# A change to a kernel

A Trainium2 kernel in raw Bass. Each change is traced through the code before it is run; then its result is given, and at the end why.

## The inputs

From the reference program:

~~~python
D_MODEL = 1024
BATCH = 1
SEQ = 256
DEPTH = 2
DN_HEADS = 8
DN_HEAD_DIM = 128
DN_WIDTH = DN_HEADS * DN_HEAD_DIM
DN_CONV = 4
DN_CHUNK = 64
SWA_Q_HEADS = 16
SWA_KV_HEADS = 2
SWA_HEAD_DIM = 64
SWA_GROUP = SWA_Q_HEADS // SWA_KV_HEADS
SWA_WIDTH = SWA_Q_HEADS * SWA_HEAD_DIM
SWA_KV_WIDTH = SWA_KV_HEADS * SWA_HEAD_DIM
WINDOW = 128
SWA_BLOCK = 128
ROPE_THETA = 500000.0
ROPE_DIM = SWA_HEAD_DIM // 4
D_FF = 2816
FFN_CONV = 3
EPS = 1e-6
IN_SIZES = (3 * DN_WIDTH, DN_WIDTH, DN_HEADS, DN_HEADS, SWA_WIDTH, SWA_KV_WIDTH, SWA_KV_WIDTH, D_MODEL, D_MODEL)
IN_TOTAL = 4 * DN_WIDTH + 2 * DN_HEADS + SWA_WIDTH + 2 * SWA_KV_WIDTH + 2 * D_MODEL
ATT_HEADS = 8
ATT_HEAD_DIM = 64
ATT_WIDTH = ATT_HEADS * ATT_HEAD_DIM
IDX_HEADS = 4
IDX_DIM = 64
TOPK_MAX = 256
Q_BLOCK = 128
M_HEADS = 4
M_HEAD_DIM = 128
M_WIDTH = M_HEADS * M_HEAD_DIM
CHUNK = 128
CONV_K = 4
ROPE_THETA_2 = 10000.0
_drawn_inputs = setup_inputs
def setup_inputs(seed=0):
    out = dict(first_inputs(seed))
    for name, value in second_inputs(seed + 1).items():
        if name != "x":
            out[name + "_2"] = value
    return out
def setup_inputs(seed=0):
    import zlib
    import numpy as np
    out = dict(_drawn_inputs(seed))
    spreads = {}
    factors = {'norm_mix': 2.865,
     'dn_norm': 3.683,
     'swa_q_norm': 8.0,
     'swa_k_norm': 8.0,
     'ffn_conv_b': 3.102,
     'ffn1_norm_2': 4.249,
     'mix_norm_2': 2.928,
     'conv_b_2': 25.696,
     'q_norm_2': 8.0,
     'k_norm_2': 8.0,
     'm_norm_2': 6.422,
     'ffn2_norm_2': 6.161}
    for name, (base, spread) in spreads.items():
        noise = np.random.default_rng([zlib.crc32(name.encode()), seed]).standard_normal(out[name].shape)
        drawn = base * np.exp(spread * noise) if base else spread * noise
        out[name] = jnp.asarray(drawn.astype(out[name].dtype))
    for name, factor in factors.items():
        out[name] = (out[name] * factor).astype(out[name].dtype)
    return out
~~~

## The kernel

This version passes the check below. Parts that the changes do not touch are left out, as marked.

~~~python
from contextlib import ExitStack
import numpy as np
import concourse.bass as bass
from concourse import mybir
F32 = mybir.dt.float32
I32 = mybir.dt.int32
F32R = mybir.dt.float32r
ALU = mybir.AluOpType
ACT = mybir.ActivationFunctionType
AXX = mybir.AxisListType.X
P = 128
T = 256
D = 1024
KT = D // P
LAYERS = 2
DFF = 2816
FT = DFF // P
FP = FT // 2
# ... lines 19 to 22 left out
NS = 3
# ... lines 24 to 35 left out
C_ALL = C_COL + 8
# ... lines 37 to 43 left out
    for at, half in ((C_PERM1, 8), (C_PERM2, 32)):
# ... lines 45 to 71 left out
VA = dict(b_ada=0, norm_mix=48, norm_ffn=56, dn_norm=64, swa_q_norm=65, swa_k_norm=66)
VB = dict(dn_conv=0)
VC = dict(ffn_conv=0, ffn_conv_b=66)
# ... lines 75 to 80 stand in the diff
        for i in range(FP + 1):
# ... lines 82 to 97 stand in the diff
        out.append(("s2", l, 0))
        for kind, n in (("aq", 2), ("qi", 1), ("qk", 4), ("vm", 2), ("om", 2), ("out", 4)):
            out.extend((kind, l, i) for i in range(n))
# ... lines 101 to 109 stand in the diff
        if key[0] == "ada":
            n_ada += 1
            M_OF.append(("modulated", n_ada))
        else:
            M[key] = n_m
            n_m += 1
            if key[0] in WHOLE:
                M_OF.append(("multiplied", n_m))
            else:
# ... lines 119 to 125 stand in the diff
        bank = [ctx.enter_context(nc.psum_tensor(f"bank{i}", [P, 512], F32)) for i in range(8)]
        L, B = bank[0:2], bank[2:8]
        LV = [b[:, :].rearrange("p (m t) -> p m t", m=2) for b in L]
        K = sb("constants", P, C_ALL)
# ... lines 130 to 132 left out
        vcol = sb("vcol", P, 8, P)
        heads = sb("heads", P, R_ALL)
        nea = sb("nea", P, 16)
        ccol = sb("ccol", P, KT)
        modc = sb("modc", P, 48)
        scol = sb("scol", P, 16)
# ... lines 139 to 149 left out
        gbb = sb("gbb", P, KT, T)
        swq = sb("swq", P, KT, T)
# ... lines 152 to 157 stand in the diff
            if len(shape) == 2:
                return v.rearrange("p (a b) -> p a b", a=shape[0])
            if len(shape) == 3:
                return v.rearrange("p (a b c) -> p a b c", a=shape[0], b=shape[1])
            return v
        qkv = ar(0, 24, T)
        QM, LL, LO = ar(6144, 4, 4, P), ar(8192, 4, 4, P), ar(10240, 4, 4, P)
        Y, YT, W = ar(12288, 4, 4, P), ar(14336, 4, 4, P), ar(16384, 4, 4, P)
# ... lines 166 to 168 left out
        CV, RV = ar(10240, 2, 512), ar(11264, 2, 512)
# ... lines 170 to 172 left out
        h_low = rounded("h_low", 12288, KT, T)
        WH = [rounded(f"weights_high{i}", 14336 + 4096 * i, KT, T) for i in range(2)]
# ... lines 175 to 181 stand in the diff
        PT = ar(3072, 2, 384)
        atT = ar(12288, KT, T)
        FA, FB = ar(4096, 2, 512), ar(5120, 2, 512)
# ... lines 185 to 191 left out
        IX, IW, IM = zf[:, 0:384], zf[:, 384:768], zf[:, 768:1152]
        IT = zf[:, 1152:1920].rearrange("p (a b) -> p a b", a=2)
        rowst = ar(0, 8, P)
        xin = ar(1024, 2, D)
        crow, hrow = ar(3072, P), ar(3200, P)
# ... lines 197 to 202 left out
        def k(at, n=P):
# ... lines 204 to 206 left out
        ident, ones = k(C_IDENT), k(C_ONES)
        def vc(tile, l, row):
            return vcol[:, VT[tile, l], row:row + 1]
        VT = {(t_, l): (3 * l + t_ if t_ < 3 else 6 + l) for t_ in range(4) for l in range(LAYERS)}
        def bcast(v, n):
            return v.unsqueeze(2).to_broadcast([P, v.shape[1], n])
        def over(v, n):
            return v.unsqueeze(1).to_broadcast([P, n, v.shape[1]])
        def sem(name):
            return ctx.enter_context(nc.semaphore(name))
        inputs_landed = sem("inputs_landed")
        output_stored = sem("output_stored")
        chunk_multiplied = sem("chunk_multiplied")
        start_transposed = sem("start_transposed")
        norm_sum = sem("norm_sum")
        mod_summed = sem("mod_summed")
# ... lines 223 to 242 left out
        m_nums = sem("m_nums")
        m_turned = sem("m_turned")
# ... lines 245 to 250 stand in the diff
        conv_done = sem("conv_done")
        chunk_modulated = sem("chunk_modulated")
        chunk_split = sem("chunk_split")
# ... lines 254 to 272 left out
        x_done = sem("x_done")
# ... lines 274 to 290 left out
        head_factor = sem("head_factor")
# ... lines 292 to 307 left out
        head_normed = sem("head_normed")
# ... lines 309 to 312 left out
        w_landed = [ctx.enter_context(nc.semaphore(f"weights_landed{i}")) for i in range(NS)]
# ... lines 314 to 317 left out
        for n, l, c in xs:
            X0[n, l] = total_x
            x_steps.append([total_x + (u + 1) * c // 4 for u in range(4)])
# ... lines 321 to 326 stand in the diff
                return conv_done, 12 * l + i + 1
            if kind == "qk":
                return conv_done, 24 + 4 * l + i + 1
            if kind in ("swq", "z", "ga", "gb", "aq", "qi", "vm", "om"):
                return in_copied, INC[key]
            if kind in ("dno", "swo"):
                return merged, 8 * l + 4 * (kind == "swo") + i + 1
            if kind == "wo":
                return x_done, X0["wo", l] + 2 * i + 2
            if kind == "out":
                return x_done, X0["out", l] + i + 1
            if kind == "ua":
                return fconv_done, FP * l + i + 1
            fi = {"ul": l, "g1": 2 + 2 * l, "u1": 2 + 2 * l, "g2": 3 + 2 * l, "u2": 3 + 2 * l}[kind]
            if kind[0] == "g":
                return ffn_act, FP * fi + i + 1
            return hidden_ready, FP * fi + i + 1
        INC, n_inc = {}, 0
        for key in chunks:
# ... lines 346 to 348 left out
        by_turn = {r: key for key, r in R.items()}
        block = ctx.enter_context(nc.Block())
        def slot(q):
            return ring[q % NS]
        wname = dict(ua="w_up", ul="w_up", g1="ffn1_w_gate_2", u1="ffn1_w_up_2", g2="ffn2_w_gate_2", u2="ffn2_w_up_2",
                     ud="w_down", d1="ffn1_w_down_2", d2="ffn2_w_down_2", ada="w_ada", dno="w_dn_out", swo="w_swa_out",
                     wo="w_o", out="w_out_2")
        wcol = dict(qkv=0, z=3072, swq=4112, ga=5392, gb=6416, ul=DFF)
# ... lines 357 to 363 stand in the diff
            total[q % NS] += 16 * (len(S1_COLS) if kind == "s1" else len(S2_COLS) if kind == "s2" else 1)
            landed[q] = total[q % NS]
        @block.sync
        def _(sp):
            n_in = [0]
# ... lines 369 to 377 stand in the diff
                    for name, r0 in rows.items():
# ... lines 379 to 392 left out
                        load(rowst[r0:r0 + src.shape[0], VT[tile, l], :], src)
# ... lines 394 to 428 stand in the diff
        @block.tensor
        def _(pe):
            mm, tr = nc.tensor.matmul, nc.tensor.transpose
            cnt = dict(rs=0, rp=0, sc=0, pt=0, pv=0, lot=0)
            def arrive(key):
                q = Q[key]
                pe.wait_ge(w_landed[q % NS], landed[q])
                if key in R and R[key] >= 2:
                    pe.wait_ge(*release(by_turn[R[key] - 2]))
                return slot(q)[:, 0:2 * D].rearrange("p (t n) -> p t n", t=KT)
            def linear3(key, high, low, norm=None):
                n = SI[key]
                wh, wl = WH[n % 2], WL[n % 2]
                pe.wait_ge(chunk_split, n + 1)
# ... lines 443 to 463 left out
            def sum_squares(ni):
                for t in range(KT):
                    if t % 2 == 0:
                        pe.wait_ge(squares_ready, 4 * ni + t // 2 + 1)
                    last = mm(B[4][:, 0:T], ones, tmp[:, t, :], start=(t == 0), stop=(t == KT - 1))
                last.then_inc(norm_sum, 1)
# ... lines 470 to 548 left out
            def ffn(ka, kb, kc, l, ni, fi):
                for i in range(FP + 1):
# ... lines 551 to 556 stand in the diff
                n = SI[kc, l, i]
                pe.wait_ge(chunk_split, n + 1)
                pe.wait_ge(hidden_ready, FP * fi + i + 1)
                wh, wl = (w[n % 2][:, :, :].rearrange("p a b -> p (a b)") for w in (WH, WL))
                for t in range(2):
                    for m in range(KT):
                        o = B[m // 2][:, (m % 2) * T:(m % 2) * T + T]
                        cols = slice(t * D + m * P, t * D + (m + 1) * P)
                        high, low = hidH[:, i % 3, t * T:(t + 1) * T], hidL[:, i % 3, t * T:(t + 1) * T]
                        mm(o, wh[:, cols], high, start=(i == 0 and t == 0 and m % 2 == 0), stop=False, skip_group_check=True)
# ... lines 567 to 577 stand in the diff
            for u, b in enumerate((B[3], B[4], B[5], L[0])):
                for m in range(2):
                    for tt in range(2):
# ... lines 581 to 599 stand in the diff
                        pe.wait_ge(head_squared, n + 1)
# ... lines 601 to 606 stand in the diff
                rope([swq[:, 2 * j:2 * j + 2, :] for j in range(4)] + [kd[:, :, :]], [True] * 5, C_PERM1)
                pe.wait_ge(rope_added, cnt["rp"])
                pe.wait_ge(head_normed, 8 * l + 8)
# ... lines 610 to 698 left out
                for i in range(4):
                    pe.wait_ge(out_squared, 4 * l + i + 1)
                    if i >= 2:
                        pe.wait_ge(out_factor, 4 * l + i - 1)
# ... lines 703 to 708 stand in the diff
                for i in range(4):
# ... lines 710 to 795 left out
        def _(dve):
            v = nc.vector
            count = [0]
            def then(*ins):
                for i in ins:
                    i.then_inc(v_chain, 1)
                count[0] += len(ins)
                dve.wait_ge(v_chain, count[0])
            B5v = B[5][:, :].rearrange("p (c n) -> p c n", c=2)
            made = [0]
            def split(upto):
                while made[0] < min(upto, len(SPLIT)):
                    n = made[0]
                    q = Q[SPLIT[n]]
                    dve.wait_ge(chunk_rounded, n + 1)
                    raw = slot(q)[:, 0:2 * D].rearrange("p (t n) -> p t n", t=KT)
                    v.tensor_tensor(WL[n % 2][:, :, :], raw, WH[n % 2][:, :, :].bitcast(F32), ALU.subtract).then_inc(chunk_split, 1)
                    made[0] += 1
            def modulate(l, i):
# ... lines 815 to 821 stand in the diff
                    if t < KT - 1:
# ... lines 823 to 828 stand in the diff
                for t in range(KT):
                    v.scalar_tensor_tensor(out=(tmp if biased else h)[:, t, :], in0=x[:, t, :], scalar=cols(t), in1=rinv[:, :],
# ... lines 831 to 834 left out
            def conv(key, n, taps, cols, bias):
                dve.wait_ge(chunk_multiplied, M[key] + 1)
# ... lines 837 to 839 left out
                dst = CV[:, n % 2, :].rearrange("p (m t) -> p m t", m=2)
                causal_taps(ps, dst, taps, cols, bias, conv_done)
            def causal_taps(ps, dst, taps, cols, bias, signal):
# ... lines 843 to 845 left out
                for s in range(1, taps):
                    ins = [v.scalar_tensor_tensor(out=dst[:, m, s:T], in0=ps[:, m, 0:T - s], scalar=cols(taps - 1 - s, m),
# ... lines 848 to 917 left out
            def hidden(key, fi, i, act, ahead):
                dve.wait_ge(chunk_multiplied, M[key] + 1)
                if i >= 2:
                    dve.wait_ge(hidden_ready, FP * fi + i - 1)
                v.tensor_tensor(HT[:, i % 2, :], act, L[R[key] % 2][:, :], ALU.mult).then_inc(hid_whole, 1)
                split(ahead)
                dve.wait_ge(hid_rounded, FP * fi + i + 1)
                v.tensor_tensor(hidL[:, i % 3, :], HT[:, i % 2, :], hidH[:, i % 3, :].bitcast(F32), ALU.subtract).then_inc(hidden_ready, 1)
            def gated_ffn(ka, kb, kc, l, fi, name):
                for i in range(FP):
                    split(SI[ka, l, i] + 2)
                    split(SI[kb, l, i] + 2)
                    dve.wait_ge(ffn_act, FP * fi + i + 1)
                    hidden((kb, l, i), fi, i, FA[:, i % 2, :], SI[kb, l, i] + (3 if i else 2))
                split(SI[kc, l, FP - 1] + 2)
                dve.wait_ge(chunk_multiplied, M[kc, l, FP - 1] + 1)
                for m in range(4):
# ... lines 935 to 940 stand in the diff
            ins = []
# ... lines 942 to 975 stand in the diff
                then(v.tensor_tensor(sm2(1, 8), B5v[:, :, 128:136], over(heads[:, R_DTB + 8 * l:R_DTB + 8 * l + 8], 2), ALU.add))
                v.scalar_tensor_tensor(out=sm(2), in0=sm(1), scalar=-1.0, in1=sm(1), op0=ALU.mult, op1=ALU.min).then_inc(d_x, 1)
                vb = VT[1, l]
                for i in range(12):
                    split(SI["qkv", l, i] + 2)
                    conv(("qkv", l, i), 12 * l + i, 4, lambda tap, m: vcol[:, vb, 24 * tap + 2 * i + m:24 * tap + 2 * i + m + 1], None)
                dve.wait_ge(d_e, l + 1)
                then(v.scalar_tensor_tensor(out=sm(3), in0=sm(1), scalar=0.0, in1=sm(3), op0=ALU.max, op1=ALU.add),
# ... lines 984 to 990 stand in the diff
                v.scalar_tensor_tensor(out=sm(7), in0=sm(4), scalar=-1.0, in1=sm(6), op0=ALU.mult, op1=ALU.mult).then_inc(d_coef, 1)
                rope([(swq[:, 2 * j:2 * j + 2, :], vc(0, l, VA["swa_q_norm"]), 2) for j in range(4)]
# ... lines 993 to 996 left out
                def exponents(g):
# ... lines 998 to 1003 left out
                    ins = [v.tensor_tensor(t1, gb_, bcast(gcc[:, c, h0:h0 + 4], P), ALU.subtract)]
# ... lines 1005 to 1049 left out
                for i in range(4):
# ... lines 1051 to 1054 left out
                    ins = v.tensor_tensor(o, o, zbuf[:, 2 * i:2 * i + 2, :], ALU.mult)
# ... lines 1056 to 1064 left out
                for i in range(4):
                    key = ("swo", l, i)
                    dve.wait_ge(chunk_multiplied, M[key] + 1)
                    y2 = yb[:, 2 * i:2 * i + 2, :]
                    then(v.tensor_tensor(y2, LV[R[key] % 2], gbb[:, 2 * i:2 * i + 2, :], ALU.mult))
                    v.tensor_tensor(mrg[:, 2 * i:2 * i + 2, :], mrg[:, 2 * i:2 * i + 2, :], y2, ALU.add).then_inc(merged, 1)
                for i in range(4):
                    key = ("wo", l, i)
                    dve.wait_ge(chunk_multiplied, M[key] + 1)
                    for m in range(2):
                        t = 2 * i + m
                        v.scalar_tensor_tensor(out=x[:, t, :], in0=LV[R[key] % 2][:, m, :], scalar=modc[:, 16 + t:17 + t],
                                                   in1=x[:, t, :], op0=ALU.mult, op1=ALU.add).then_inc(x_done, 1)
# ... lines 1078 to 1090 stand in the diff
                        dve.wait_ge(hidden_ready, FP * l + i - 1)
                    fa, fb = FA[:, i % 2, :], FB[:, i % 2, :]
# ... lines 1093 to 1106 stand in the diff
                                               in1=x[:, t, :], op0=ALU.mult, op1=ALU.add).then_inc(x_done, 1)
            for l in range(LAYERS):
# ... lines 1109 to 1112 left out
                dve.wait_ge(chunk_multiplied, M["s2", l, 0] + 1)
# ... lines 1114 to 1214 left out
        def _(act):
            a_ = nc.scalar.activation
            count = [0]
            def then(*ins):
                for i in ins:
                    i.then_inc(a_chain, 1)
                count[0] += len(ins)
                act.wait_ge(a_chain, count[0])
# ... lines 1223 to 1226 left out
            def split(upto):
                while made[0] < min(upto, len(SPLIT)):
                    n = made[0]
                    q = Q[SPLIT[n]]
                    act.wait_ge(w_landed[q % NS], landed[q])
                    if n >= 2:
                        act.wait_ge(chunk_multiplied, M[SPLIT[n - 2]] + 1)
                    a_(WH[n % 2][:, :, :], slot(q)[:, 0:2 * D].rearrange("p (t n) -> p t n", t=KT), ACT.Copy).then_inc(chunk_rounded, 1)
                    made[0] += 1
# ... lines 1236 to 1263 left out
            def attention(nh, sink):
                def exps(lot):
# ... lines 1266 to 1269 left out
                    for b in range(2):
                        for h4 in range(4):
                            s = SP[:, buf, h4, 0:P] if b == 0 else SP[:, buf, h4, P:3 * P]
                            ins = a_(s, s, ACT.Exp, bias=nm[:, b, h4:h4 + 1], scale=1.0, accum_out=rs[:, b, h4:h4 + 1])
# ... lines 1274 to 1279 left out
                def copies():
                    for _ in range(4):
# ... lines 1282 to 1287 left out
                        if turned[0] % 2 == 0 and turned[0] >= 2:
                            pair = pairs[0]
                            act.wait_ge(head_weighed, 2 * pair + 2)
                            a_(atT[:, pair % (nh // 2), :], L[pair % 2][:, 0:T], ACT.Copy).then_inc(pair_copied, 1)
# ... lines 1292 to 1294 left out
                for lot in range(n):
                    if lot + 1 < n:
                        exps(lot + 1)
# ... lines 1298 to 1304 stand in the diff
                a_(hidH[:, i % 3, :], HT[:, i % 2, :], ACT.Copy).then_inc(hid_rounded, 1)
            def silu_of_gate(key, fi, i):
                split(SI[key] + 3)
                act.wait_ge(chunk_multiplied, M[key] + 1)
# ... lines 1309 to 1316 stand in the diff
            a_(cosr[:, :], tc_, ACT.Sin, bias=col(COL_HPI), scale=-1.0).then_inc(start_a, 1)
            for l in range(LAYERS):
                split(SI["qkv", l, 0] + 1)
                norm(2 * l, 0)
                act.wait_ge(chunk_multiplied, M["s1", l, 0] + 1)
# ... lines 1322 to 1325 left out
                a_(kd[:, :, :], LV[R["s1", l, 0] % 2], ACT.Copy).then_inc(in_copied, 1)
                a_(sm(3), sm(3), ACT.Ln, bias=col(COL_ONE), scale=1.0).then_inc(d_e, 1)
# ... lines 1328 to 1348 left out
                for g in range(4):
# ... lines 1350 to 1357 left out
                    a_(tl, tl, ACT.Exp).then_inc(d_exp, 1)
# ... lines 1359 to 1367 left out
                    rsqrt(ORV[:, i, :], B[i % 2][:, :], 1.0 / P, 0.0, out_factor)
# ... lines 1369 to 1375 stand in the diff
                    a_(FA[:, i % 2, :], FB[:, i % 2, :], ACT.Silu).then_inc(ffn_act, 1)
                    round_hidden("ul", "ud", l, l, i)
                split(SI["ud", l, FP - 1] + 2)
            for l in range(LAYERS):
# ... lines 1380 to 1386 left out
                act.wait_ge(chunk_multiplied, M["s2", l, 0] + 1)
# ... lines 1388 to 1421 left out
                a_(sm(24, 8), sm(24, 8), ACT.Exp).then_inc(m_expd, 1)
# ... lines 1423 to 1431 left out
        def _(pool):
            g_ = nc.gpsimd
            def rope_squares(pieces):
# ... lines 1435 to 1442 stand in the diff
                        qq = qkv[:, 2 * i:2 * i + 2, :]
                        g_.tensor_tensor(HSQ[:, i, :].rearrange("p (m t) -> p m t", m=2), qq, qq, ALU.mult).then_inc(head_squared, 1)
                    else:
                        n = 8 * l + i - 8
                        pool.wait_ge(head_factor, n + 1)
                        qq = qkv[:, 2 * i - 16:2 * i - 14, :]
                        g_.tensor_tensor(qq, qq, RV[:, n % 2, :].rearrange("p (m t) -> p m t", m=2), ALU.mult).then_inc(head_normed, 1)
                pool.wait_ge(chunk_multiplied, M["swq", l, 3] + 1)
                rope_squares([(j, swq[:, 2 * j:2 * j + 2, :], INC["swq", l, j]) for j in range(4)] + [(4, kd[:, :, :], INC["s1", l, 0])])
                for s in range(LEVELS):
                    for g in range(4):
                        if s == 0:
# ... lines 1455 to 1459 left out
                        g_.tensor_tensor(LO[:, g, :, :], LL[:, g, :, :], over(k(C_LV + s * P), 4), ALU.mult).then_inc(offdiag_ready, 1)
                pool.wait_ge(step_copied, 12 * l + 12)
# ... lines 1462 to 1474 stand in the diff
    for name, value in given.items():
# ... lines 1476 to 1481 left out
~~~

## The check

Each version is built for the chip and then run in the instruction-level simulator with its race detector on. The run must end, and the outputs must be finite and agree with the reference within bounds. A version can fail by a data race, a semaphore race, a deadlock, NaN or inf, wrong values, a read of memory that it has not written, or a refusal by the build. The simulator fills memory that was never written with NaN and refuses most reads of bytes that still belong to an earlier tile. The race detector takes semaphore waits and drains, with what follows from them, as order. Queue order serves between TensorE's matmuls and transposes, except in the row-tile case below; on another engine it does not order a compute instruction's write after an earlier compute instruction's read, whatever the distance. It also counts as data races, when nothing orders them, two engines on one PSUM bank and 32-partition quadrant, reads included; two matmuls from different row tiles of one tiling mode into one bank and quadrant; and two Pool instructions in which different Q7 cores both read or both write the same 16 partitions, the cores being counted from each operand's start partition. A wait on an engine's compute instruction covers its earlier compute instructions. Most reads of SBUF or PSUM bytes last written under another tensor's name are refused, padding included.

## Change 1, to the kernel above

~~~diff
--- before.py
+++ after.py
@@ -75,6 +75,17 @@
 VD = dict(ffn1_norm_2=0, mix_norm_2=8, ffn2_norm_2=16, conv_w_2=24, conv_b_2=56, q_norm_2=64, k_norm_2=65, m_norm_2=66)
 V_ROWS = (67, 96, 88, 70)
 R_ALOG, R_DTB, R_SINK, R_GB, R_ALL = 0, 16, 32, 64, 80
+ADA_V = (4, 5, 6, 7, 0, 1)
+ADR_AFTER = dict(z=2, ga=3, gb=4, swq=5)
+GROUPS = [(l, g) for l in range(LAYERS) for g in range(6)]
+SIDE = [(0, 2), (0, 3)] + [(0, i) for i in range(8, 24)] + [(1, i) for i in range(24)]
+def side_after(chunks):
+    at = {}
+    for l, start, n, j0, j1 in ((0, ("qkv", 0, 0), 28, 2, 18), (0, ("ua", 0, 0), 28, 18, 26), (1, ("qkv", 1, 0), 28, 26, 42)):
+        q0 = chunks.index(start)
+        for j in range(j0, j1):
+            at.setdefault(q0 + (j - j0) * n // (j1 - j0), []).append(j)
+    return at
 def schedule():
     out = []
     def ffn(kind_a, kind_b, kind_d, l, ada=None):
@@ -82,16 +93,19 @@
             if i < FP:
                 out.append((kind_a, l, i))
                 out.append((kind_b, l, i))
-            if ada is not None:
-                out.extend(("ada", ada, 2 * i + m) for m in range(2))
+            elif ada is not None:
+                out.extend(("adr", ada, g) for g in (0, 1))
             if i >= 1:
                 out.append((kind_d, l, i - 1))
     for l in range(LAYERS):
         if l == 0:
-            out.extend(("ada", 0, i) for i in range(24))
+            out.extend(("ada", 0, i) for i in ADA_V)
+            out.extend(("adr", 0, g) for g in (0, 1))
         out.append(("s1", l, 0))
         for kind, n in (("qkv", 12), ("z", 4), ("ga", 4), ("gb", 4), ("swq", 4), ("dno", 4), ("swo", 4), ("wo", 4)):
             out.extend((kind, l, i) for i in range(n))
+            if kind in ADR_AFTER:
+                out.append(("adr", l, ADR_AFTER[kind]))
         ffn("ua", "ul", "ud", l, ada=l + 1 if l + 1 < LAYERS else None)
     for l in range(LAYERS):
         ffn("g1", "u1", "d1", l)
@@ -101,9 +115,11 @@
         ffn("g2", "u2", "d2", l)
     return out
 def build(nc, a, out):
-    chunks = schedule()
+    turns = schedule()
+    chunks = [key for key in turns if key[0] != "adr"]
     Q = {key: q for q, key in enumerate(chunks)}
     unbanked = ("ada", "ud", "d1", "d2")
+    side_at = side_after(chunks)
     M, M_OF, n_m, n_ada = {}, [], 0, 0
     SI, SPLIT, WHOLE = {}, [], ("s1", "s2", "vm", "dno", "swo", "wo", "out")
     for key in chunks:
@@ -119,7 +135,7 @@
                 SI[key] = len(SPLIT)
                 SPLIT.append(key)
                 M_OF.append(("split", len(SPLIT)))
-    R = {key: r for r, key in enumerate(k for k in chunks if k[0] not in unbanked)}
+    R = {key: r for r, key in enumerate(k for k in turns if k[0] not in unbanked)}
     with ExitStack() as ctx:
         def sb(name, *shape, dt=F32):
             return ctx.enter_context(nc.sbuf_tensor(name, list(shape), dt))
@@ -152,6 +168,8 @@
         kd = sb("kd", P, 2, T)
         vtok = sb("vtok", P, 2, P)
         small = sb("small", P, 512)
+        acc = sb("acc", P, 2, D)
+        side = [sb(f"side{i}", P, 2 * D) for i in range(2)]
         def ar(at, *shape):
             n = int(np.prod(shape))
             v = arena[:, at:at + n]
@@ -175,7 +193,6 @@
         WL = [rounded(f"weights_low{i}", 16384 + 4096 * i, KT, T) for i in range(2)]
         hidH, hidL = rounded("hidden_high", 0, 3, 512), rounded("hidden_low", 1536, 3, 512)
         HT = ar(3072, 2, 512)
-        acc = ar(6144, 6 * D)
         HSQ = ar(6144, 8, 512)
         tmp = ar(4096, KT, T)
         SP = ar(0, 2, 4, 384)
@@ -245,6 +262,14 @@
         vector_order = sem("vector_order")
         scalar_order = sem("scalar_order")
         pool_order = sem("pool_order")
+        c_landed = sem("c_landed")
+        c_turned = sem("c_turned")
+        c_col = sem("c_col")
+        c_exp = sem("c_exp")
+        c_ready = sem("c_ready")
+        side_landed = [ctx.enter_context(nc.semaphore(f"side_landed{i}")) for i in range(2)]
+        side_summed = sem("side_summed")
+        mod_ready = sem("mod_ready")
         start_v = sem("start_v")
         squares_ready = sem("squares_ready")
         norm_ready = sem("norm_ready")
@@ -321,6 +346,8 @@
             total_x += c
         def release(key):
             kind, l, i = key
+            if kind == "adr":
+                return mod_ready, GROUPS.index((l, i)) + 1
             if kind in ("s1", "s2"):
                 return in_copied, INC[key]
             if kind == "qkv":
@@ -357,7 +384,7 @@
         wcol2 = dict(aq=0, qi=640, qk=964, vm=1988, om=2500)
         S1_COLS = ((0, 5136, 256), (256, 4096, 16))
         S2_COLS = ((0, 512, 64), (64, 896, 64), (128, 576, 64), (192, 960, 4), (196, 3012, 8))
-        N_IN = 4 + LAYERS * (8 + 1 + 2 + 10) + 4
+        N_IN = 2 + LAYERS * (8 + 1 + 2 + 10) + 4
         landed = {}
         total = [0] * NS
         for q, (kind, _, _) in enumerate(chunks):
@@ -369,9 +396,49 @@
             def load(dst, src):
                 sp.dma_start(dst, src).then_inc(inputs_landed, 16)
                 n_in[0] += 1
-            load(K[:, :], a["shape_constants"])
+            def load_chunk(q):
+                kind, l, i = chunks[q]
+                if q >= NS:
+                    use, n_used = M_OF[q - NS]
+                    if use == "multiplied":
+                        sp.wait_ge(chunk_multiplied, n_used)
+                    elif use == "split":
+                        sp.wait_ge(chunk_split, n_used)
+                    else:
+                        sp.wait_ge(chunk_modulated, n_used)
+                s = slot(q)
+                if kind in ("s1", "s2"):
+                    w = a["w_in" if kind == "s1" else "w_in_2"][l].rearrange("(t p) n -> p t n", p=P)
+                    dst = s[:, :].rearrange("p (t n) -> p t n", t=KT)
+                    for at, c0, n in (S1_COLS if kind == "s1" else S2_COLS):
+                        sp.dma_start(dst[:, :, at:at + n], w[:, :, c0:c0 + n]).then_inc(w_landed[q % NS], 16)
+                    return
+                if kind in ("ud", "d1", "d2"):
+                    w = a[wname[kind]][l].rearrange("(t p) n -> p t n", p=P)
+                    sp.dma_start(s[:, 0:2 * D].rearrange("p (t n) -> p t n", t=2), w[:, 2 * i:2 * i + 2, :]).then_inc(w_landed[q % NS], 16)
+                    return
+                if kind in wcol2:
+                    w, c0 = a["w_in_2"], wcol2[kind]
+                elif kind in ("qkv", "z", "swq", "ga", "gb"):
+                    w, c0 = a["w_in"], wcol[kind]
+                else:
+                    w, c0 = a[wname[kind]], wcol.get(kind, 0)
+                c0 += 256 * i
+                sp.dma_start(s[:, 0:2 * D].rearrange("p (t n) -> p t n", t=KT),
+                             w[l].rearrange("(t p) n -> p t n", p=P)[:, :, c0:c0 + 256]).then_inc(w_landed[q % NS], 16)
+            def load_side(j):
+                l, i = SIDE[j]
+                if j >= 2:
+                    sp.wait_ge(side_summed, j - 1)
+                sp.dma_start(side[j % 2][:, :].rearrange("p (t n) -> p t n", t=KT),
+                             a["w_ada"][l].rearrange("(t p) n -> p t n", p=P)[:, :, 256 * i:256 * i + 256]).then_inc(side_landed[j % 2], 16)
+            sp.dma_start(K[:, :], a["shape_constants"]).then_inc(c_landed, 16)
+            sp.dma_start(crow[0:KT, :], a["c"].rearrange("a (k p) -> (a k) p", p=P)).then_inc(c_landed, 16)
+            for q in range(NS):
+                load_chunk(q)
             load(xin[:, :, :], a["x"][0].rearrange("(b p) d -> p b d", p=P))
-            load(crow[0:KT, :], a["c"].rearrange("a (k p) -> (a k) p", p=P))
+            load_side(0)
+            load_side(1)
             load(posi[:, :], a["positions"])
             for l in range(LAYERS):
                 for tile, rows in ((0, VA), (1, VB), (2, VC), (3, VD)):
@@ -394,35 +461,10 @@
             for at, name, n in ((R_ALOG, "dn_a_log", 16), (R_DTB, "dn_dt_bias", 16), (R_SINK, "swa_sinks", 32), (R_GB, "gate_b_2", 16)):
                 load(hrow[0:1, at:at + n], a[name].rearrange("(o l) n -> o (l n)", o=1))
             assert n_in[0] == N_IN, n_in
-            for q, (kind, l, i) in enumerate(chunks):
-                if q >= NS:
-                    use, n_used = M_OF[q - NS]
-                    if use == "multiplied":
-                        sp.wait_ge(chunk_multiplied, n_used)
-                    elif use == "split":
-                        sp.wait_ge(chunk_split, n_used)
-                    else:
-                        sp.wait_ge(chunk_modulated, n_used)
-                s = slot(q)
-                if kind in ("s1", "s2"):
-                    w = a["w_in" if kind == "s1" else "w_in_2"][l].rearrange("(t p) n -> p t n", p=P)
-                    dst = s[:, :].rearrange("p (t n) -> p t n", t=KT)
-                    for at, c0, n in (S1_COLS if kind == "s1" else S2_COLS):
-                        sp.dma_start(dst[:, :, at:at + n], w[:, :, c0:c0 + n]).then_inc(w_landed[q % NS], 16)
-                    continue
-                if kind in ("ud", "d1", "d2"):
-                    w = a[wname[kind]][l].rearrange("(t p) n -> p t n", p=P)
-                    sp.dma_start(s[:, 0:2 * D].rearrange("p (t n) -> p t n", t=2), w[:, 2 * i:2 * i + 2, :]).then_inc(w_landed[q % NS], 16)
-                    continue
-                if kind in wcol2:
-                    w, c0 = a["w_in_2"], wcol2[kind]
-                elif kind in ("qkv", "z", "swq", "ga", "gb"):
-                    w, c0 = a["w_in"], wcol[kind]
-                else:
-                    w, c0 = a[wname[kind]], wcol.get(kind, 0)
-                c0 += 256 * i
-                sp.dma_start(s[:, 0:2 * D].rearrange("p (t n) -> p t n", t=KT),
-                             w[l].rearrange("(t p) n -> p t n", p=P)[:, :, c0:c0 + 256]).then_inc(w_landed[q % NS], 16)
+            for q in range(NS, len(chunks)):
+                load_chunk(q)
+                for j in side_at.get(q, ()):
+                    load_side(j)
             sp.wait_ge(final_copied, 4)
             sp.dma_start(out[0].rearrange("(b p) d -> p b d", p=P), xin2[:, :, :]).then_inc(output_stored, 16)
             sp.wait_ge(output_stored, 16)
@@ -551,6 +593,9 @@
                     if i < FP:
                         linear3((ka, l, i), h_high, h_low, norm=ni if i == 0 else None)
                         linear3((kb, l, i), h_high, h_low)
+                    elif ka == "ua" and l + 1 < LAYERS:
+                        mod_reduce(l + 1, 0)
+                        mod_reduce(l + 1, 1)
                     if i >= 1:
                         down(kc, l, i - 1, fi)
             def down(kc, l, i, fi):
@@ -567,11 +612,25 @@
                         mm(o, wh[:, cols], low, start=False, stop=False, skip_group_check=True)
                         last = mm(o, wl[:, cols], high, start=False, stop=(i == FP - 1 and t == 1), skip_group_check=True)
                 last.then_inc(chunk_multiplied, 1)
+            def mod_reduce(l, g):
+                n = GROUPS.index((l, g))
+                if n < 2:
+                    pe.wait_ge(chunk_modulated, 6)
+                if n == 0:
+                    pe.wait_ge(side_summed, 2)
+                if n >= 2:
+                    pe.wait_ge(side_summed, 4 * n - 2)
+                if R["adr", l, g] >= 2:
+                    pe.wait_ge(*release(by_turn[R["adr", l, g] - 2]))
+                for m in range(KT):
+                    last = mm(L[R["adr", l, g] % 2][:, m:m + 1], acc[:, n % 2, m * P:(m + 1) * P], ones[:, 0:1], start=True, stop=True)
+                last.then_inc(mod_summed, 1)
+            pe.wait_ge(c_landed, 32)
+            tr(L[1][:, 0:KT], crow[0:KT, :], ident[0:KT, 0:KT]).then_inc(c_turned, 1)
             pe.wait_ge(inputs_landed, 16 * N_IN)
             for v in range(8):
                 n = V_ROWS[v % 3] if v < 6 else V_ROWS[3]
                 tr(B[v // 4][:, (v % 4) * P:(v % 4) * P + n], rowst[0:n, v, :], ident[0:n, 0:n])
-            tr(B[2][:, 0:KT], crow[0:KT, :], ident[0:KT, 0:KT])
             mm(B[2][:, P:P + R_ALL], ones[0:1, :], hrow[0:1, 0:R_ALL], start=True, stop=True)
             pe.wait_ge(start_v, 1)
             mm(B[2][:, T:2 * T], ones[0:1, :], posf[0:1, :], start=True, stop=True).then_inc(start_transposed, 1)
@@ -581,19 +640,17 @@
                         last = tr(b[:, m * T + tt * P:m * T + (tt + 1) * P], xin[:, tt, (2 * u + m) * P:(2 * u + m + 1) * P], ident)
                 last.then_inc(start_transposed, 1)
             for l in range(LAYERS):
+                sum_squares(2 * l)
                 if l == 0:
-                    pe.wait_ge(start_v, 4)
-                sum_squares(2 * l)
-                pe.wait_ge(chunk_modulated, 24 * (l + 1))
-                for m in range(48):
-                    last = mm(B[5][:, m:m + 1], acc[:, m * P:(m + 1) * P], ones[:, 0:1], start=True, stop=True)
-                last.then_inc(mod_summed, 1)
+                    mod_reduce(0, 0)
+                    mod_reduce(0, 1)
                 special("s1", l, 2 * l)
                 for i in range(12):
                     linear3(("qkv", l, i), h_high, h_low)
                 for kind in ("z", "ga", "gb"):
                     for i in range(4):
                         linear3((kind, l, i), h_high, h_low)
+                    mod_reduce(l, ADR_AFTER[kind])
                 for i in range(4):
                     linear3(("swq", l, i), h_high, h_low)
                     for n in (8 * l + 2 * i, 8 * l + 2 * i + 1):
@@ -601,6 +658,7 @@
                         if n >= 2:
                             pe.wait_ge(head_factor, n - 1)
                         mm(B[n % 2][:, :], ones, HSQ[:, n % 8, :], start=True, stop=True).then_inc(head_sum_done, 1)
+                mod_reduce(l, ADR_AFTER["swq"])
                 pe.wait_ge(d_glog, l + 1)
                 glog = sm2(0, 8)
                 mm(B[5][:, 0:16], k(C_TRIU), sm(0), start=True, stop=True).then_inc(decay_sums, 1)
@@ -703,6 +761,7 @@
                     mm(B[i % 2][:, :], ones, OSQ[:, i, :], start=True, stop=True).then_inc(osum_done, 1)
                 pe.wait_ge(out_factor, 4 * l + 4)
                 pe.wait_ge(in_copied, INC["swq", l, 3])
+                pe.wait_ge(mod_ready, 6 * l + 6)
                 attention(16, swq, lambda hh: hh // 8, lambda hh, tt: vtok[:, tt, 64 * (hh // 8):64 * (hh // 8) + 64])
                 pe.wait_ge(out_normed, l + 1)
                 pe.wait_ge(pair_copied, cnt["pv"] // 2)
@@ -815,7 +874,7 @@
                 q = Q["ada", l, i]
                 dve.wait_ge(w_landed[q % NS], landed[q])
                 w = slot(q)[:, 0:2 * D].rearrange("p (t n) -> p t n", t=KT)
-                dst = acc[:, 256 * i:256 * i + 256]
+                dst = acc[:, i // 4, 256 * (i % 4):256 * (i % 4) + 256]
                 then(v.tensor_scalar(dst, w[:, 0, :], ccol[:, 0:1], None, ALU.mult))
                 for t in range(1, KT):
                     ins = v.scalar_tensor_tensor(out=dst, in0=w[:, t, :], scalar=ccol[:, t:t + 1], in1=dst, op0=ALU.mult, op1=ALU.add)
@@ -823,6 +882,15 @@
                         then(ins)
                     else:
                         ins.then_inc(chunk_modulated, 1)
+            def modulation(l, g):
+                n, va = GROUPS.index((l, g)), VT[0, l]
+                dve.wait_ge(mod_summed, n + 1)
+                cols = modc[:, KT * g:KT * g + KT]
+                v.tensor_tensor(cols, L[R["adr", l, g] % 2][:, 0:KT], vcol[:, va, KT * g:KT * g + KT], ALU.add).then_inc(mod_ready, 1)
+                if g in (1, 4):
+                    at, w0 = (0, 48) if g == 1 else (8, 56)
+                    dve.wait_ge(mod_ready, n + 1)
+                    then(v.scalar_tensor_tensor(out=scol[:, at:at + KT], in0=cols, scalar=1.0, in1=vcol[:, va, w0:w0 + KT], op0=ALU.add, op1=ALU.mult))
             def scale(ni, cols, biased):
                 dve.wait_ge(x_done, x_steps[ni][3])
                 dve.wait_ge(norm_factor, ni + 1)
@@ -935,6 +1003,15 @@
                     xx = x[:, 2 * m:2 * m + 2, :]
                     v.scalar_tensor_tensor(out=xx, in0=B[m][:, :].rearrange("p (m t) -> p m t", m=2), scalar=0.5, in1=xx,
                                                op0=ALU.mult, op1=ALU.add).then_inc(x_done, 1)
+            dve.wait_ge(c_turned, 1)
+            v.tensor_copy(ccol[:, :], L[1][:, 0:KT]).then_inc(c_col, 1)
+            dve.wait_ge(c_exp, 1)
+            then(v.tensor_scalar_add(modc[:, 0:KT], modc[:, 0:KT], 1.0))
+            then(v.reciprocal(modc[:, 0:KT], modc[:, 0:KT]))
+            v.tensor_tensor(ccol[:, :], ccol[:, :], modc[:, 0:KT], ALU.mult).then_inc(c_ready, 1)
+            dve.wait_ge(c_ready, 1)
+            for i in ADA_V[0:2]:
+                modulate(0, i)
             dve.wait_ge(inputs_landed, 16 * N_IN)
             v.tensor_copy(posf[0:1, :], posi[:, :]).then_inc(start_v, 1)
             dve.wait_ge(start_transposed, 1)
@@ -942,34 +1019,28 @@
             for n in range(8):
                 r = V_ROWS[n % 3] if n < 6 else V_ROWS[3]
                 ins.append(v.tensor_copy(vcol[:, n, 0:r], B[n // 4][:, (n % 4) * P:(n % 4) * P + r]))
-            ins.append(v.tensor_copy(ccol[:, :], B[2][:, 0:KT]))
             ins.append(v.tensor_copy(heads[:, :], B[2][:, P:P + R_ALL]))
             ins.append(v.tensor_scalar(ta, B[2][:, T:2 * T], col(COL_INV), None, ALU.mult))
             then(*ins)
             v.tensor_scalar(tb_, ta, float(1 / (2 * np.pi)), 12582912.0, ALU.mult, ALU.add).then_inc(start_v, 1)
+            for u, b in enumerate((B[3], B[4], B[5], L[0])):
+                dve.wait_ge(start_transposed, u + 2)
+                v.tensor_copy(x[:, 2 * u:2 * u + 2, :], b[:, :].rearrange("p (m t) -> p m t", m=2)).then_inc(x_done, 1)
             dve.wait_ge(start_v, 2)
             then(v.tensor_scalar(tb_, tb_, 12582912.0, None, ALU.subtract))
             then(v.scalar_tensor_tensor(out=ta, in0=tb_, scalar=-6.28125, in1=ta, op0=ALU.mult, op1=ALU.add))
             then(v.scalar_tensor_tensor(out=ta, in0=tb_, scalar=-(2 * np.pi - 6.28125), in1=ta, op0=ALU.mult, op1=ALU.add))
             then(v.tensor_scalar(ta, ta, 3.1415925, -3.1415925, ALU.min, ALU.max))
             v.scalar_tensor_tensor(out=tc_, in0=ta, scalar=-1.0, in1=ta, op0=ALU.mult, op1=ALU.max).then_inc(start_v, 1)
-            for u, b in enumerate((B[3], B[4], B[5], L[0])):
-                dve.wait_ge(start_transposed, u + 2)
-                v.tensor_copy(x[:, 2 * u:2 * u + 2, :], b[:, :].rearrange("p (m t) -> p m t", m=2)).then_inc(x_done, 1)
             dve.wait_ge(start_a, 1)
-            then(v.tensor_scalar_add(modc[:, 0:KT], modc[:, 0:KT], 1.0), v.tensor_scalar(nea[:, :], nea[:, :], -1.0, None, ALU.mult))
-            then(v.reciprocal(modc[:, 0:KT], modc[:, 0:KT]))
-            v.tensor_tensor(ccol[:, :], ccol[:, :], modc[:, 0:KT], ALU.mult).then_inc(start_v, 1)
-            dve.wait_ge(start_v, 4)
+            then(v.tensor_scalar(nea[:, :], nea[:, :], -1.0, None, ALU.mult))
+            for i in ADA_V[2:]:
+                modulate(0, i)
             for l in range(LAYERS):
                 va = VT[0, l]
                 if l == 0:
-                    for i in range(24):
-                        modulate(0, i)
-                dve.wait_ge(mod_summed, l + 1)
-                then(v.tensor_tensor(modc[:, :], B[5][:, 0:48], vcol[:, va, 0:48], ALU.add))
-                then(v.scalar_tensor_tensor(out=scol[:, 0:8], in0=modc[:, 8:16], scalar=1.0, in1=vcol[:, va, 48:56], op0=ALU.add, op1=ALU.mult),
-                     v.scalar_tensor_tensor(out=scol[:, 8:16], in0=modc[:, 32:40], scalar=1.0, in1=vcol[:, va, 56:64], op0=ALU.add, op1=ALU.mult))
+                    modulation(0, 0)
+                    modulation(0, 1)
                 split(SI["qkv", l, 0] + 1)
                 scale(2 * l, lambda t: scol[:, t:t + 1], True)
                 dve.wait_ge(chunk_multiplied, M["s1", l, 0] + 1)
@@ -984,7 +1055,9 @@
                      v.tensor_scalar_add(sm(4), sm(4), 1.0))
                 v.tensor_tensor(sm2(0, 8), sm2(3, 8), over(nea[:, 8 * l:8 * l + 8], 2), ALU.mult).then_inc(d_glog, 1)
                 then(v.reciprocal(sm(4), sm(4)))
-                split(SI["swq", l, 3] + 1)
+                for kind in ("z", "ga", "gb", "swq"):
+                    split(min(SI[kind, l, 3] + 2, SI["swq", l, 3] + 1))
+                    modulation(l, ADR_AFTER[kind])
                 dve.wait_ge(decay_sums, l + 1)
                 v.tensor_copy(sm(5), B[5][:, 0:16]).then_inc(d_gcc, 1)
                 dve.wait_ge(d_egc, l + 1)
@@ -1078,13 +1151,7 @@
                 split(SI["ua", l, 0] + 2)
                 scale(2 * l + 1, lambda t: scol[:, 8 + t:9 + t], True)
                 vf = VT[2, l]
-                for i in range(FP + 1):
-                    if l == 0:
-                        for m in range(2):
-                            if i >= 1:
-                                modulate(1, 2 * i - 2 + m)
-                    if i == FP:
-                        break
+                for i in range(FP):
                     split(SI["ul", l, i] + 2)
                     dve.wait_ge(chunk_multiplied, M["ua", l, i] + 1)
                     if i >= 2:
@@ -1093,14 +1160,14 @@
                     causal_taps(LV[R["ua", l, i] % 2], fb.rearrange("p (m t) -> p m t", m=2), 3,
                                 lambda tap, m: vcol[:, vf, FT * tap + 2 * i + m:FT * tap + 2 * i + m + 1],
                                 lambda m: vcol[:, vf, 66 + 2 * i + m:67 + 2 * i + m], fconv_done)
-                    if l and i:
+                    if i:
                         split(SI["ul", l, i] + 3)
                     dve.wait_ge(ffn_act, FP * l + i + 1)
-                    hidden(("ul", l, i), l, i, fa, SI["ul", l, i] + (3 if i and l else 2))
+                    hidden(("ul", l, i), l, i, fa, SI["ul", l, i] + (3 if i else 2))
                 split(SI["ud", l, FP - 1] + 1)
-                if l == 0:
-                    for m in range(2):
-                        modulate(1, 2 * FP + m)
+                if l + 1 < LAYERS:
+                    modulation(l + 1, 0)
+                    modulation(l + 1, 1)
                 dve.wait_ge(chunk_multiplied, M["ud", l, FP - 1] + 1)
                 for t in range(KT):
                     v.scalar_tensor_tensor(out=x[:, t, :], in0=B[t // 2][:, (t % 2) * T:(t % 2) * T + T], scalar=modc[:, 40 + t:41 + t],
@@ -1298,7 +1365,7 @@
                     copies()
                 lots[0] += n
             def round_hidden(kb, kc, l, fi, i):
-                split(SI[kb, l, i] + (3 if i and (kb != "ul" or l) else 2))
+                split(SI[kb, l, i] + (3 if i else 2))
                 act.wait_ge(hid_whole, FP * fi + i + 1)
                 if i >= 3:
                     act.wait_ge(chunk_multiplied, M[kc, l, i - 3] + 1)
@@ -1309,8 +1376,9 @@
                 if i >= 2:
                     act.wait_ge(hidden_ready, FP * fi + i - 1)
                 a_(FA[:, i % 2, :], L[R[key] % 2][:, :], ACT.Silu).then_inc(ffn_act, 1)
+            act.wait_ge(c_col, 1)
+            a_(modc[:, 0:KT], ccol[:, :], ACT.Exp, scale=-1.0).then_inc(c_exp, 1)
             act.wait_ge(start_v, 2)
-            then(a_(modc[:, 0:KT], ccol[:, :], ACT.Exp, scale=-1.0))
             a_(nea[:, :], heads[:, R_ALOG:R_ALOG + 16], ACT.Exp).then_inc(start_a, 1)
             act.wait_ge(start_v, 3)
             then(a_(sinr[:, :], ta, ACT.Sin))
@@ -1369,7 +1437,7 @@
                 attention(16, True)
                 norm(2 * l + 1, 24, ahead=SI["ua", l, 0] + 2)
                 for i in range(FP):
-                    split(SI["ul", l, i] + (3 if i and l else 2))
+                    split(SI["ul", l, i] + (3 if i else 2))
                     act.wait_ge(fconv_done, FP * l + i + 1)
                     if i >= 2:
                         act.wait_ge(hidden_ready, FP * l + i - 1)
@@ -1435,8 +1503,29 @@
                 for j, src, n in pieces:
                     pool.wait_ge(in_copied, n)
                     g_.tensor_tensor(RSQ[:, j, :].rearrange("p (m t) -> p m t", m=2), src, src, ALU.mult).then_inc(rope_squared, 1)
+            pooled = [0]
+            def then(*ins):
+                for i in ins:
+                    i.then_inc(pool_order, 1)
+                pooled[0] += len(ins)
+                pool.wait_ge(pool_order, pooled[0])
+            def side_sum(j):
+                n = GROUPS.index((SIDE[j][0], SIDE[j][1] // 4))
+                pool.wait_ge(side_landed[j % 2], 16 * (j // 2 + 1))
+                if n >= 2:
+                    pool.wait_ge(mod_summed, n - 1)
+                w = side[j % 2][:, :].rearrange("p (t n) -> p t n", t=KT)
+                then(*[g_.tensor_tensor(w[:, u:u + 4, :], w[:, u:u + 4, :], bcast(ccol[:, u:u + 4], 256), ALU.mult) for u in (0, 4)])
+                then(g_.tensor_tensor(w[:, 0:4, :], w[:, 0:4, :], w[:, 4:8, :], ALU.add))
+                then(g_.tensor_tensor(w[:, 0:2, :], w[:, 0:2, :], w[:, 2:4, :], ALU.add))
+                c0 = 256 * (SIDE[j][1] % 4)
+                g_.tensor_tensor(acc[:, n % 2, c0:c0 + 256], w[:, 0, :], w[:, 1, :], ALU.add).then_inc(side_summed, 1)
+            pool.wait_ge(c_ready, 1)
+            side_sum(0)
+            side_sum(1)
             for l in range(LAYERS):
                 for i in range(16):
+                    side_sum(2 + 24 * l + i)
                     if i < 8:
                         n = 8 * l + i
                         pool.wait_ge(silu_done, 12 * l + i + 1)
@@ -1462,13 +1551,16 @@
                 for i in range(4):
                     o = oT[:, 2 * i:2 * i + 2, :]
                     g_.tensor_tensor(OSQ[:, i, :].rearrange("p (m t) -> p m t", m=2), o, o, ALU.mult).then_inc(out_squared, 1)
+                if l + 1 < LAYERS:
+                    for j in range(18, 26):
+                        side_sum(j)
             for l in range(LAYERS):
                 pool.wait_ge(chunk_multiplied, M["om", l, 1] + 1)
                 rope_squares([(0, swq[:, 0:2, :], INC["aq", l, 0]), (1, swq[:, 2:4, :], INC["aq", l, 1]), (3, kd[:, :, :], INC["s2", l, 0])])
 def kernel(**inputs):
     import concourse.bacc as bacc
     from concourse.bass_utils import run_bass_kernel_spmd
-    nc = bacc.Bacc("TRN2", target_bir_lowering=False, num_devices=1)
+    nc = bacc.Bacc("TRN2", target_bir_lowering=False, num_devices=1, dynamic_dma_scratch_size=1024)
     arrays, aps = {}, {}
     given = {n: np.ascontiguousarray(v) for n, v in inputs.items()}
     given["shape_constants"] = shape_constants()
~~~

### Trace

1. Hunks in order.
 - Constants: `ADA_V`, `ADR_AFTER`, `GROUPS`, `SIDE`, `side_after` are new.
 - `schedule`/`build`: "adr" entries take turns in `R` (banks `L`) but are not loaded chunks.
 - Buffers: `acc` leaves the arena and becomes [P,2,D]; two `side` tiles of 2*D fp32 are added.
 - Semaphores: `c_*`, `side_landed` x2, `side_summed`, `mod_ready`. `release` gains "adr". `N_IN` drops by 2.
 - SP: `load_chunk`, `load_side`, new load order.
 - PE: `mod_reduce`, early transpose of `crow` into `L[1]`, calls before `special("s1", ...)` in layer 0, after z, ga, gb, swq and in the FFN.
 - DVE: `modulate` target, `modulation`, start chain reordered, splits changed.
 - ACT: early Exp, splits changed.
 - Pool: `side_sum`, called twice after the `c_ready` wait, in the 16-trip loop and after `out_squared`.
 - `Bacc` gets `dynamic_dma_scratch_size=1024`.

2. Start chain: is anything read before it lands? SP increments `c_landed` by 16 for `K` and 16 for `crow`, and PE waits 32, so both have landed. PE transposes into `L[1]`, then `c_turned`; DVE copies to `ccol`, then `c_col`; ACT writes `modc[:, 0:KT]`, then `c_exp`; DVE finishes and raises `c_ready`. `K` no longer counts in `inputs_landed`, but DVE reaches it through `c_turned` and ACT through `c_col`. Pool waits `c_ready`. `start_v` now totals 3, and ACT's last printed wait there is 3. This chain is ordered.

3. `L` banks at the first turns: adr(0,0) has R=0 and adr(0,1) R=1, so neither waits on `release`. `L[0]` last held the x transposes of u=3. `sum_squares(0)` comes first and waits `squares_ready` up to 4; the lines producing it are left out, though squares of x need x copied. `L[1]` held the `c` transpose, read by DVE before its `modulate` calls; `pe.wait_ge(chunk_modulated, 6)` covers that earlier read.

4. Counts of `side_summed`. `SIDE` indices: 0,1 are (0,2),(0,3); 2..17 are (0,8..23); 18..41 are (1,0..23). Group n=2 needs indices 2..5, six sums, and `4 * n - 2` is 6. n=4, group (0,4), needs i=16..19, indices 10..13: 14 sums, and 4*4-2=14. n=6 needs 18..21: 22. n=11 needs 38..41: 42. The values are right. The slot `acc[:, n % 2]` is rewritten after `pool.wait_ge(mod_summed, n - 1)`, which is the completion of reduce n-2; PE's reduce order 0..11 matches `GROUPS`.

5. Are `side` loads confused? Load j waits `side_summed` j-1, so sum j-2, on the same tile and semaphore, is done before the next DMA. `side_landed[j % 2]` reaches 16*(j//2+1) only with that load. No mixed counts.

6. Can Pool produce those sums when PE asks? In the loop `for i in range(16)`, each trip calls `side_sum(2 + 24 * l + i)` and then its head work. For l=0:
 - i=0: sum 2, then wait `silu_done` 1. Count 3.
 - i=3: sum 5, so six sums. Preceding waits reach only `silu_done` 3. z's reduce, n=2, is served.
 - i=7: sum 9, ten sums, after `silu_done` 7. ga's reduce, n=3, wants 10: served.
 - i=8: sum 10, 11 sums. Group 4 requires `mod_summed` 3, met by n=2's reduce. Then the else branch has n = 0: `pool.wait_ge(head_factor, n + 1)`, that is 1.
 
 Sums 11, 12, 13 lie in trips i=9, 10, 11, behind this wait in Pool's strict FIFO queue.

7. Who raises `head_factor` to 1? PE's `mm(B[n % 2][:, :], ones, HSQ[:, n % 8, :], ...).then_inc(head_sum_done, 1)` sums the squared head. It stands inside `for i in range(4): linear3(("swq", l, i), ...)`. The ACT lines that turn the sum into the factor are left out, but the factor depends on that sum, and the printed PE sum for it is only here. PE itself treats it as following the sum (`if n >= 2: pe.wait_ge(head_factor, n - 1)`).

8. What precedes the swq loop on PE? `for kind in ("z", "ga", "gb"):` four `linear3`, then `mod_reduce(l, ADR_AFTER[kind])`. For gb, g=4, n=4: `pe.wait_ge(side_summed, 14)`. The swq head sums come after. So PE before swq needs 14 sums; Pool stands at 11 until `head_factor` is 1; that needs PE past this wait. The cycle closes.

9. Does another place break it? SP's side loads: `at` for l=0 is q0 + (j-2)*28//16. j=12 comes after q0+17 and waits 11: met. j=13 comes after q0+19, the fourth ga chunk, and waits 12, never reached. SP therefore halts before issuing gb 0, which is q0+20, so PE in fact stalls at gb's `arrive`, `w_landed` short. This is a second closure of the same cycle: SP waits on Pool, Pool on the head sum, PE on SP. DVE's modulation(0,4) and ACT's gb work wait behind it. Nothing in the printed lines frees Pool.

10. Remaining places. `modulation` writes `modc[:, 0:16]` for layer 1 before the final x update, which reads columns 40..47: disjoint. FFN turns ua10, ul10, adr0, adr1 release through `fconv_done` 11 and `hidden_ready` 11, both raised by DVE before its `modulation(1, 0)`: no cycle. Attention's `L` use gets `mod_ready` 6*l+6, matching group 5. Pool's tensors use partition start 0 throughout, with `then` waits between dependent steps, so no cross-core overlap. `mod_reduce` writes at most 8 columns of a bank with separate start/stop columns and no accumulation, so cleared bits do no harm. SBUF growth is 8 KiB + 16 KiB per partition; the change shrinks the DMA scratch, which the Trainium skill's SBUF page gives as a 16 KiB carveout. The full total cannot be formed because most allocations are left out.

11. Weighing. No race was found in the start-up before the stall. A space refusal remains possible but unshown. The wait cycle among PE, Pool and SP in layer 0 around gb is independent of timing: Pool's twelfth sum lies behind a head factor which only the later swq phase can yield. The forecast is a hang in layer 0.

Verdict before the run: it deadlocks (chance of passing: 4 in 100).

### Result

The version deadlocked.

~~~text
DeadlockException: Deadlock detected!
simulate(): machine quiescent with 14 timeline(s) still parked — deadlock:
  Core 0: ACT waits for SP, SP waits for PL, PL waits for ACT.
  Core 0: ACT is stuck at I-21238 (EventSemaphore, just before kernel.py:1301): weights_landed0 (Sem205) is 160 and must be >= 176. SP I-188 (DMACopy, kernel.py:427) would add 16, but comes 1 instruction after I-186, where SP is stuck; 96 more instructions would add to it.
  Core 0: SP is stuck at I-186 (DMACopy, kernel.py:433): side_summed (Sem138) is 11 and must be >
~~~

## Trying a fix

Steps 6 to 9 found it. The message's SP line, cut after "must be >", shows `side_summed` at 11; step 9's load j=13 needs 12. Its ACT line, `weights_landed0` 160 against 176, is gb 0. A repair must finish the side sums before Pool's `head_factor` waits, in both layers.

~~~diff
--- before.py
+++ after.py
@@ -1526,5 +1526,6 @@
             for l in range(LAYERS):
                 for i in range(16):
-                    side_sum(2 + 24 * l + i)
+                    for j in range(2 * i, min(2 * i + 2, 16)):
+                        side_sum(2 + 24 * l + j)
                     if i < 8:
                         n = 8 * l + i
~~~

Two sums per trip put all sixteen into trips 0 to 7, ahead of any `head_factor` wait. gb's 14 sums are done in trip 5, and SP's last wait, 16, in trip 6. Trip 4 now waits for z's reduce and trip 6 for ga's; neither needs a squared head in the printed lines. Counts and index order stay. Left-out ACT lookahead, or a race after the old stall, is the remaining risk; a pass is likelier than not. Chance of passing: 77 in 100.

The patched version passed the check.

The run confirms that the cycle is gone and that no second fault showed; the patched version was not run on a chip. The patch cures the fault in both layers. It gives up side sums beside the head-factor trips, and head squares wait for z's reduce from trip 4 on and for ga's from trip 6 on. In the forecast, "SP's last wait, 16" is false: 16 is the last for loads 2 to 17, and later `load_side` calls wait up to 40. The "must finish the side sums" before it is too strict: ahead of swq 0 the printed waits of PE and SP ask for only twelve of a layer's sixteen loop sums, and what the left-out ACT lines ask for is not shown.

## Why change 1 failed

The deciding rule is from the code: in an in-order queue, a wait must not stand ahead of an increment that its own producer needs. Before the change Pool's loop held only head work and SP's loads waited on no Pool sum, so no `head_factor` wait stood ahead of a sum that PE or SP needed before the swq phase. A chip would hang too: the Trainium skill's hang page names unsatisfiable semaphore waits, and the cycle holds for any timing (not run on a chip).

The trace in hindsight. The forecast was right. Steps 6 and 9 decided it.

One detail of step 9 is false. Its "PE in fact stalls at gb's `arrive`" does not hold: gb goes through `linear3`, whose printed wait is `pe.wait_ge(chunk_split, n + 1)`. DVE's `split` raises that only after ACT's `split`, so it is ACT that waits on the load, as the message shows. Step 7 rests on left-out ACT lines for `head_factor`, which the message's "PL waits for ACT" supports.

Step 8's closure, PE wanting 14 sums before swq, is real arithmetic, but SP stopped first. The patched version lacks it, because no head-factor wait precedes a layer's sixteen sums in that loop. The space doubt in step 10 is settled for the simulator build, since the program ran.

To carry over. When work is interleaved into an in-order engine's existing loop, check for each trip whether an older wait there depends on a stage that cannot begin until the new work's later increments arrive, including through the DMA queue that feeds both.
